# A change to a kernel

A Trainium2 kernel in raw Bass. Each change is traced through the code before it is run; then its result is given, and at the end why.

## The inputs

From the reference program:

~~~python
D_MODEL = 1024
BATCH = 1
SEQ = 256
DEPTH = 1
CHUNK = 64
Q_BLOCK = 128
D_A = D_MODEL // 2
N_A = 64
H_A = D_A // N_A
LORA_W = max(32, int(round(1.8 * D_A ** 0.5 / 32)) * 32)
LORA_A = max(32, int(round(1.8 * D_A ** 0.5 / 32)) * 32)
LORA_G = max(32, int(round(0.6 * D_A ** 0.8 / 32)) * 32)
LNX_EPS = 64e-5
D_B = D_MODEL // 2
HD_B = 64
H_B = D_B // HD_B
D_FF = ((8 * D_MODEL // 3 + 255) // 256) * 256
RMS_EPS = 1e-6
SHIFT_COLS = 3 * D_A + LORA_W + LORA_A + LORA_G
FOX_COLS = 3 * D_B + H_B
IN_COLS = SHIFT_COLS + FOX_COLS + 2 * D_MODEL
GRID_W = 64
CTX_LEN = 256
RET_HEADS = 4
RET_DK = 256
RET_DV = 512
RET_CHUNK = 128
FOURIER_GROUPS = 4
FOURIER_DG = 256
D_FF_2 = 2816
ROPE_BASE = 10000.0
EPS = 1e-6
N_MOD = 9
RET_QK = RET_HEADS * RET_DK
RET_V = RET_HEADS * RET_DV
FOURIER_W = FOURIER_GROUPS * FOURIER_DG
IN_COLS_2 = 2 * RET_QK + 2 * RET_V + FOURIER_W + 2 * D_MODEL
_drawn_inputs = setup_inputs
def setup_inputs(seed=0):
    out = dict(first_inputs(seed))
    for name, value in second_inputs(seed + 1).items():
        if name != "x":
            out[name + "_2"] = value
    return out
def setup_inputs(seed=0):
    import zlib
    import numpy as np
    out = dict(_drawn_inputs(seed))
    spreads = {}
    factors = {'rwkv_w_up': 8.0,
     'rwkv_a0': 5.093,
     'rwkv_k_k': 4.852,
     'rwkv_k_a': 3.773,
     'rwkv_lnx_g': 4.125,
     'rwkv_lnx_b': 8.0,
     'fox_q_norm': 7.586,
     'fox_k_norm': 8.0,
     'ffn2_norm': 2.987,
     'c_ctx_2': 3.62,
     'b_ada_2': 3.15,
     'norm_ffn1_2': 8.0,
     'norm_mix_2': 8.0,
     'ret_gn_w_2': 25.451,
     'norm_ffn2_2': 30.2,
     'norm_final_2': 8.094}
    for name, (base, spread) in spreads.items():
        noise = np.random.default_rng([zlib.crc32(name.encode()), seed]).standard_normal(out[name].shape)
        drawn = base * np.exp(spread * noise) if base else spread * noise
        out[name] = __import__('jax').numpy.asarray(drawn.astype(out[name].dtype))
    for name, factor in factors.items():
        out[name] = (out[name] * factor).astype(out[name].dtype)
    return out
~~~

## The kernel

This version passes the check below. Parts that the changes do not touch are left out, as marked.

~~~python
from contextlib import ExitStack
import numpy as np
import concourse.bass as bass
from concourse import mybir
F32 = mybir.dt.float32
F32R = mybir.dt.float32r
ALU = mybir.AluOpType
ACT = mybir.ActivationFunctionType
AX_X = mybir.AxisListType.X
P = 128
ROWS = 256
DM = 1024
KT = DM // P
# ... lines 14 to 19 left out
NC = ROWS // CH
RH, RDV = 4, 512
# ... lines 22 to 26 left out
PHASE = {}
def _phase(name, marks):
    PHASE[name] = len(MARKS)
# ... lines 30 to 43 left out
_phase("four_in", [1, 2] * 2)
# ... lines 45 to 58 left out
EVEN, ODD = ROWS // 2 + 2, ROWS // 2
BOTH = EVEN + ODD
# ... lines 61 to 93 left out
NORM = {n: k for k, n in enumerate(("na", "nb", "nf", "nc", "nd", "ng", "nh", "ni", "nj"))}
NORM_H = {n: k for k, n in enumerate(("na", "nb", "nc", "nf", "ne", "ng", "nh", "ni"))}
NORM_ACC = {n: k for k, n in enumerate(("na", "nb", "nf", "nc", "ng", "nh", "ni", "nj"))}
# ... lines 97 to 99 left out
for _name, _w in [("n1", 8), ("nm", 8), ("mu", 14), ("w0", 4), ("a0", 4), ("kk", 4), ("ka", 4), ("rk", 4),
                  ("lnxg", 4), ("lnxb", 4), ("fb", 1), ("qn", 1), ("kn", 1), ("n2", 8), ("nf", 8),
# ... lines 102 to 113 left out
def build(nc, stream, xin, params, consts, lora, bada, rope, dft, edge, iota, out):
    with ExitStack() as ctx:
        sems = {}
        def S(name):
            if name not in sems:
                sems[name] = ctx.enter_context(nc.semaphore(name))
            return sems[name]
# ... lines 121 to 142 left out
        NT = sb("NT", [P, KT, ROWS], D0 + 8192)
        NT2 = sb("NT2", [P, KT, ROWS], A0 + 49152)
# ... lines 145 to 162 left out
        LB = sb("LB", [P, RH, 4], off)
# ... lines 164 to 199 left out
        AR = sb("AR", [P, IT, NC, 2, CH], B2)
        BK = sb("BK", [P, IT, NC, 2, CH], C0)
        AV = sb("AV", [P, IT, NC, 2, CH], D0)
# ... lines 203 to 208 left out
        TTNK = sb("TTNK", [P, NC, 2, IT, CH], A0)
        TTR = sb("TTR", [P, NC, 2, IT, CH], A0 + 8192)
        X2 = sb("X2", [P, NC, 2, IT, CH], A0 + 16384)
        ZM = sb("ZM", [P, NC, IT, CH], A0 + 24576)
        BKR = sb("BKR", [P, NC, 2, IT, CH], A0 + 40960)
        AVR = sb("AVR", [P, NC, 2, IT, CH], A0 + 49152)
        WM = sb("WM", [P, NC, IT, CH], A0 + 57344)
# ... lines 216 to 218 left out
        GT = sb("GT", [P, NC - 1, IT, CH], A0 + 24576)
        ST = sb("ST", [P, NC, IT, CH], A0 + 36864)
# ... lines 221 to 235 left out
        RV = sb("RV", [P, 4, RH * RDV], A0 + 16384)
# ... lines 237 to 253 left out
        FX = [[sb(f"FX{q}{r}", [P, 512], o) for r, o in enumerate(oo)]
              for q, oo in enumerate(((A0 + 57408, A0 + 59456), (A0 + 61504, CON0 + CCOLS["lmask"][0] * 4)))]
        DFT = sb("DFT", [P, 2, BOTH + 8], B1)
        ZZ = sb("ZZ", [P, 8, BOTH], A0 + 49152)
        XS = sb("XS", [P, 2, 4, BOTH], A0, F32R)
# ... lines 259 to 266 left out
        M2_HI = sb("M2_HI", [P, KT, ROWS], A0, F32R)
        M2_LO = sb("M2_LO", [P, KT, ROWS], A0 + 8192, F32R)
        SG2 = sb("SG2", [P, 4, ROWS], A0 + 49152)
        MT2 = sb("MT2", [P, 2, 3, ROWS], A0 + 53248)
        PS = ctx.enter_context(nc.psum_tensor("PS", [P, 8, 512], F32))
        BK8 = [PS[:, i] for i in range(8)]
        ADAP = BK8[7]
        def gate_at(t):
            if t < 8:
                return G1[:, t]
            return G2[:, 2 * (t - 8) + 1] if t < 12 else G2[:, 2 * (t - 12)]
        def gate_psum(t):
            if t < 2:
# ... lines 280 to 290 stand in the diff
        NORM_BANK = dict(na=4, nb=3, nf=5, nc=2, nd=3, ng=3, nh=2, ni=2, nj=3)
        def sums(name):
            return BK8[NORM_BANK[name]][:, ROWS:ROWS + (4 if name == "nd" else 2)]
        def spread_of(name):
            return BK8[5][:, 0:512] if name == "nd" else BK8[NORM_BANK[name]][:, 0:ROWS]
        psum_ready = S("psum_ready")
        landed = [S(f"landed{i}") for i in range(RING)]
        hi_done, lo_done = S("hi_done"), S("lo_done")
        ada_used = S("ada_used")
        def raw(s):
            return RAW_OF[("w", s)]
        def split_hi(act, s, j=None, j0=0):
            if s >= NW:
                return
            u = raw(s)
            if s in FOLD:
                act.wait_ge(S("fold"), FOLD[s] + 1)
                act.wait_ge(psum_ready, MARK0[s - RING + 1])
                nc.scalar.activation(W_HI[s % RING][:], WSUM[:, FOLD[s] % 2], ACT.Copy).then_inc(hi_done, 1)
                return
            if j is None:
                act.wait_ge(landed[PLACE[u]], 16 * TURN[u])
                if s >= RING:
                    act.wait_ge(psum_ready, MARK0[s - RING + 1])
            else:
                act.wait_ge(landed[PLACE[u]], (j - j0) * 16 + 16 * TURN[u])
                act.wait_ge(psum_ready, (j - j0) * 12 + MARK0[s - RING + 1])
            nc.scalar.activation(W_HI[s % RING][:], RAW[PLACE[u]][:], ACT.Copy).then_inc(hi_done, 1)
# ... lines 319 to 330 left out
        def two(acc, w_hi, w_lo, x_hi, first, last=False):
# ... lines 332 to 338 left out
        def _(sp):
# ... lines 340 to 343 left out
            def free_raw(u, j=None, j0=0):
# ... lines 345 to 349 left out
                elif kind == "w":
# ... lines 351 to 376 left out
        def _(pool):
# ... lines 378 to 383 left out
            pool.dma_start(XC[:, 1], xin[1]).then_inc(S("ctx_in"), 16)
# ... lines 385 to 393 left out
            pool.wait_ge(S("d_arg"), RH)
            pool.dma_start(DFT[:], dft).then_inc(S("dft_in"), 16)
            pool.wait_ge(S("rscores"), RH)
# ... lines 397 to 399 left out
        def _(pe):
# ... lines 401 to 414 left out
            def norm(name, tmp=NT):
                for k in range(KT):
                    norm_sum(name, k, tmp)
# ... lines 418 to 441 left out
            def ffn(f, name, halves, h_name, then):
# ... lines 443 to 458 left out
                def up(t, s, j=None, j0=0):
# ... lines 460 to 483 left out
                    elif t == 0:
# ... lines 485 to 498 left out
                    for w in range(2):
                        for k in range(KT):
# ... lines 501 to 504 left out
                            elif halves == 1 and (t < FT - 1 or w == 0):
# ... lines 506 to 512 left out
                def down(i, s, j=None, j0=0):
# ... lines 514 to 536 left out
                    if i == 10 and then != "nd":
                        norm(then)
                def down_last(s):
# ... lines 540 to 542 left out
                    for q, t, part in ([(q, 0, None) for q in range(4)] + [(q, 1, False) for q in range(4)] + [(q, 1, True) for q in range(4)] +
# ... lines 544 to 552 left out
                        elif t == 0 and q < 12:
                            pe.wait_ge(S("main_added"), q - 3)
                        elif t == 0:
# ... lines 556 to 566 left out
                        if q == 9:
                            norm(then)
                        if q == 11:
                            norm_spread(then)
                if halves == 2:
                    pe.wait_ge(S("set_up"), 4)
                    pe.wait_ge(S("norm_h"), KT * NORM_H["nf"] + KT)
# ... lines 574 to 593 left out
            def cols(name, banks, rhs_hi, rhs_lo, n, out_sem, kt=KT, tiles=2, first=None, behind=None, only=None, free=None, within={}, tile0=0):
# ... lines 595 to 598 left out
                for s in units if only is None else [s0 + only]:
# ... lines 600 to 618 left out
                    for w, k in ([(w, k) for k in range(kt) for w in range(tiles)] if turns else
# ... lines 620 to 623 left out
                        elif k == 0 and tile >= len(banks):
# ... lines 625 to 660 left out
            def ada(n):
                for m in range(ada_at[0], min(ada_at[0] + n, ADA * 4)):
                    d, j = m // 4, m % 4
                    g, k = d // 4, 2 * (d % 4) + j // 2
                    u = RAW_OF[("a", d)]
                    if m == 0:
                        pe.wait_ge(S("sc_done"), 1)
                    if m % 4 == 0:
                        pe.wait_ge(landed[PLACE[u]], 16 * TURN[u])
                    z = MODR - 2 + MODR * k - 2 * g
                    last = nc.tensor.matmul(ADAP[MODR * j:MODR * (j + 1)], SCZ[:, z:z + MODR], RAW[PLACE[u]][:, j * 512:(j + 1) * 512],
                                            start=(m < 4), stop=(m >= ADA * 4 - 4))
                    if m % 4 == 3:
                        last.then_inc(ada_used, 1)
                ada_at[0] = min(ada_at[0] + n, ADA * 4)
# ... lines 676 to 686 left out
            ada(4)
            norm_spread("nb")
            ada(4)
            xh, xl = (lambda k: H_HI[:, 0, k]), (lambda k: H_LO[:, 0, k])
            cols("fox_qk", [4, 5, 6], xh, xl, ROWS, "fqk_out", first=("norm_hi", "norm_h", KT * NORM_H["nb"]),
                 behind={1: lambda: ada(4), 2: lambda: ada(4), 3: lambda: ada(4)})
# ... lines 693 to 722 left out
            ada(4)
# ... lines 724 to 734 left out
            ada(4)
# ... lines 736 to 741 left out
            ada(4)
# ... lines 743 to 745 left out
            ada(4)
# ... lines 747 to 749 left out
            ada(4)
            rwkv_unit(6)
            ada(4)
# ... lines 753 to 756 left out
            ada(4)
# ... lines 758 to 785 left out
                            last = product(i, 1, r, w, (w + r) % 2, 4 + r)
                    else:
                        for r in range(2):
                            product(i, 0, r, 1 - r, 0, 2)
                            product(i, 1, r, r, 0, 4 + r)
                        for r in range(2):
                            product(i, 0, r, 1 - r, 1, 3)
                        for r in range(2):
                            last = product(i, 1, r, 1 - r, 1, 4 + r)
                last.then_inc(S("tt"), 1)
            def gate(t, k0=0, k1=KT):
                s, w = PHASE["gates"] + t // 2, t % 2
                if k0 == 0:
# ... lines 799 to 805 stand in the diff
                sl = s % RING
                for k in range(k0, k1):
                    c = (w * KT + k) * P
                    last = three(gate_psum(t), W_HI[sl][:, c:c + P], W_LO[sl][:, c:c + P], xh(k), xl(k), k == 0, k == KT - 1)
                if k1 == KT:
                    last.then_inc(psum_ready, 1)
            pe.wait_ge(S("fv_out"), 2)
            gate(0, 0, 4)
            pe.wait_ge(S("bk_ready"), 1)
            pe.wait_ge(S("av_ready"), 1)
            turn(0, 0, BK)
            pe.wait_ge(S("bo_done"), 1)
            products(0)
            turn(0, 1, AV)
            for c in range(1, NC):
# ... lines 821 to 824 left out
            for c in range(NC):
# ... lines 826 to 834 left out
            def scores(h):
# ... lines 836 to 838 left out
                else:
                    pe.wait_ge(S("gate_out"), 2)
# ... lines 841 to 884 left out
            def z_step(n):
                lev, c = 1 + n // 2, 2 * (n % 2)
                pe.wait_ge(S("z_out"), NC + 2 * n)
                if lev == 1:
                    pe.wait_ge(S("xm_init"), c + 2)
                else:
                    pe.wait_ge(S("x_add"), NC * (lev - 2) + c + 2)
# ... lines 892 to 899 left out
            def x_step(n):
                lev, c = 1 + n // 2, 2 * (n % 2)
                pe.wait_ge(S("z_out"), NC + 2 * n + 2)
# ... lines 903 to 930 left out
            ada(4)
# ... lines 932 to 934 left out
            pe.wait_ge(S("gate_out"), 4)
            for n in range(10):
                x_step(n)
                if n < 9:
                    if n:
                        pe.wait_ge(S("gate_out"), min(n + 4, 11))
                    z_step(n + 1)
                if n < NH:
                    if n + 1 < NH:
                        scores(n + 1)
                    turn_probs(n)
                ada(4 if n % 2 else 8)
                gate(n + 4)
                if n < NH:
                    values(n)
            def fox(m):
                s, w = PHASE["fox_proj"] + m // 4, m % 4
                if w == 0:
# ... lines 953 to 962 stand in the diff
                    last = three(fox_psum(m), W_HI[sl][:, c:c + P], W_LO[sl][:, c:c + P], YB_HI[:, k], YB_LO[:, k], k == 0, k == 3)
                last.then_inc(psum_ready, 1)
            def sa_step(c):
                pe.wait_ge(S("x_add"), 4 * NC + c + 1)
                if c:
                    pe.wait_ge(S("state"), c)
                    pe.wait_ge(S("gt_out"), c)
                    pe.wait_ge(S("sa_even"), c)
                    pe.wait_ge(S("sa_odd"), c)
                for i in range(IT):
                    o = slice(i * CH, (i + 1) * CH)
                    for p0 in (0, CH):
                        last = nc.tensor.matmul(BK8[2][p0:p0 + CH, o], X2[p0:p0 + CH, c, 1, i], WM[p0:p0 + CH, c, i],
# ... lines 976 to 981 left out
            def gt_step(c):
                pe.wait_ge(S("x_add"), 4 * NC + c + 1)
# ... lines 984 to 998 left out
                last.then_inc(S("st"), 1)
            def y_step(c):
                pe.wait_ge(S("sa_even"), c + 1)
                pe.wait_ge(S("sa_odd"), c + 1)
                for i0, carried in ((0, False), (0, True), (1, True), (1, False)):
                    for i in (i0, i0 + 2):
                        for q in range(2):
                            p0 = CH * q
                            y = BK8[i // 2][p0:p0 + CH, (i % 2) * ROWS + c * CH:(i % 2) * ROWS + (c + 1) * CH]
                            if carried and c:
                                last = nc.tensor.matmul(y, ST[p0:p0 + CH, c, i], AR[p0:p0 + CH, i, c, 1], start=(i0 == 1), stop=(i0 == 0))
                            elif not carried:
                                last = nc.tensor.matmul(y, AVR[:, c, q, i], TTR[:, c, q, i], start=(i0 == 0 or c == 0), stop=(i0 == 1 or c == 0))
# ... lines 1012 to 1033 stand in the diff
            state_step(2)
            y_step(2)
            fox(1)
            sa_step(3)
            fox(2)
            y_step(3)
# ... lines 1040 to 1049 stand in the diff
            cols("rwkv_proj", [0, 1, 2, 3], lambda k: YA_HI[:, k], lambda k: YA_LO[:, k], ROWS, "oa_out", kt=4, tiles=4, first=("ya_split", 0),
                 behind={0: lambda: (ada(4), norm_spread("nf")), 1: lambda: ada(4)})
            pe.wait_ge(S("ob_out"), 8)
            cols("out", [4, 6, 3, 1], lambda k: M_HI[:, k], lambda k: M_LO[:, k], ROWS, "x_out1", first=("m_split", 0), behind={0: lambda: ada(4)})
            norm_sum("nc", 0)
            norm_sum("nc", 6)
            keep_clock(1, 0)
            norm_sum("nc", 7)
            keep_clock(1, 0)
            norm_spread("nc")
            keep_clock(2, 0)
            ffn(1, "ffn2", 1, "nc", "nd")
            ffn(2, "ffn3", 2, "ne", "ng")
            def ret_q_free(tile):
                if 2 <= tile < 6:
                    pe.wait_ge(S("down_added"), 256 + 3 + tile)
                elif tile >= 6:
                    pe.wait_ge(S("rq_out"), 4)
            cols("ret_q", [0, 1, 4, 5, 6, 7, 4, 5], xh, xl, ROWS, "rq_out", first=("norm_hi", "norm_h", KT * NORM_H["ng"]),
                 behind={1: lambda: norm("nh", NT3), 2: lambda: norm_spread("nh")}, free=ret_q_free)
# ... lines 1070 to 1075 left out
            def beside(n):
                if n < 4:
                    rows("four_in", 2, [(0, 0), (0, P)], [4, 5], "fx_out", only=n)
                else:
                    if n == 4:
                        pe.wait_ge(S("fx_out"), 4)
                    cols("ret_g", [4, 5], xh, xl, ROWS, "rg_out", only=n - 4)
            for h in range(RH + 1):
                if h < RH:
# ... lines 1085 to 1095 left out
                beside(2 * h)
# ... lines 1097 to 1099 left out
                if h < RH:
                    pe.wait_ge(S("pt_out"), h + 1)
                    if h == 0:
                        pe.wait_ge(S("rv_out"), 16)
                    for i in range(4):
                        for kt in range(4):
                            last = nc.tensor.matmul(BK8[2 + i // 2][:, (i % 2) * ROWS:(i % 2 + 1) * ROWS],
                                                    RV[:, kt, h * RDV + i * P:h * RDV + (i + 1) * P], PT[:, kt],
                                                    start=(kt == 0), stop=(kt == 3))
                    last.then_inc(S("pv_done"), 1)
                if h == RH:
                    beside(2 * h + 1)
                if h >= 1:
                    pe.wait_ge(S("tile_sum"), 2 * h)
                    nc.tensor.matmul(BK8[7][:, 0:ROWS], con("ones"), SQ[:, 0], start=True, stop=True).then_inc(S("rvar_sum"), 1)
                if h < RH:
# ... lines 1116 to 1134 stand in the diff
                    for k in range(2):
                        last = nc.tensor.matmul(BK8[g % 2][:, o:o + n], DFT[:, k, o:o + P], ZZ[:, 2 * g + k, o:o + n], start=(k == 0), stop=(k == 1))
                if g < 3:
                    last.then_inc(S("xm"), 1)
            for q in range(8):
                last = nc.tensor.matmul(BK8[1][0:4, BOTH:BOTH + EVEN], DFT[:, q % 2, BOTH + 3 - q // 2:BOTH + 7 - q // 2], ZZ[:, q, 0:EVEN], start=(q == 0), stop=(q == 7))
            last.then_inc(S("xm"), 1)
            def four(s):
                wait_unit(s)
                sl = s % RING
                for w in range(2):
                    m = 2 * FOLD[s] + w
                    if m >= 3:
                        pe.wait_ge(S("of_out"), m - 2)
# ... lines 1149 to 1182 left out
        def _(act):
# ... lines 1184 to 1186 left out
            def square(name, half, k, sem, v, tmp=NT):
                act.wait_ge(S(sem), v)
                A(tmp[:, k], XC[:, half, k], ACT.Square).then_inc(S("norm_sq"), 1)
# ... lines 1190 to 1192 left out
            def round_rows(name, half, k, shift=None, tmp=NT):
                act.wait_ge(S("norm_t"), KT * NORM_H[name] + k + 1)
                if shift is None:
                    ins = A(H_HI[:, half, k], tmp[:, k], ACT.Copy)
                else:
                    ins = A(H_HI[:, half, k], tmp[:, k], ACT.Identity, bias=MOD[:, shift[0] + k, shift[1]:shift[1] + 1])
                ins.then_inc(S("norm_hi"), 1)
            def ffn(f, name, halves, behind={}):
                n = halves * ROWS
                s0 = PHASE[name]
                def silu(t, mark, j=None, j0=0):
# ... lines 1204 to 1207 left out
                    if halves == 1:
                        gs = (0, 1, 1, 2)[f] * (2 * FT - 1) + 2 * t + 1
                        A(SILU[:, t % 2, ROWS:512], BK8[2 * (t % 2)][:, ROWS:512], ACT.Copy).then_inc(S("low_out"), 1)
                        if t < FT - 1:
                            act.wait_ge(psum_ready, mark + 1 if j is None else (j - j0) * 12 + mark + 1)
                            A(PROD[:, t % 2, ROWS:512], BK8[2 * (t % 2) + 1][:, ROWS:512], ACT.Copy).then_inc(S("low_out"), 1)
# ... lines 1214 to 1237 left out
                if halves == 2:
                    act.wait_ge(S("mod_tr"), 2)
                    A(MROWS[1][:], BK8[0], ACT.Copy).then_inc(S("mod_rows"), 1)
# ... lines 1241 to 1244 left out
            for k in range(KT):
                square("na", 0, k, f"x_in{k // 4}", 16)
# ... lines 1247 to 1255 left out
            for k in range(KT):
                square("nb", 0, k, "down_added", 80 + k + 1)
# ... lines 1258 to 1262 left out
            for t in range(8):
# ... lines 1264 to 1266 left out
                A((FQ, FK)[t // 4][:, t % 4], BK8[4 + t % 3][:, 0:ROWS], ACT.Copy).then_inc(S("fqk_out"), 1)
# ... lines 1268 to 1300 left out
            A(GG[:], pair(2), ACT.Copy).then_inc(S("gg_done"), 1)
# ... lines 1302 to 1330 left out
            A(AV[:, :, :, 0], AR[:, :, :, 0], ACT.Copy).then_inc(S("av_a"), 1)
            act.wait_ge(S("v_cen"), 1)
            A(AV[:, :, :, 1], pair(0).rearrange("p i (c t) -> p i c t", c=NC), ACT.Copy).then_inc(S("av_ready"), 1)
            for r in range(2):
                act.wait_ge(psum_ready, MARK0[PHASE["fox_v"]] + 2 + r)
                A(FV[:, r], BK8[5 + r], ACT.Copy).then_inc(S("fv_out"), 1)
            split_hi(act, PHASE["gates"] + 1)
            g0 = PHASE["gates"]
            def gate_copy(t):
                act.wait_ge(psum_ready, MARK0[g0] + t + 1)
                A(GRAW[:, t] if t < 8 else gate_at(t), gate_psum(t), ACT.Copy).then_inc(S("gate_out"), 1)
            def gate_out(t):
                act.wait_ge(psum_ready, MARK0[g0] + t + 1)
                A(gate_at(t), gate_psum(t), ACT.Sigmoid).then_inc(S("gate_out"), 1)
            def w_copy(c):
                act.wait_ge(S("w"), c + 1)
                A(WM[:, c].rearrange("p i v -> p (i v)"), BK8[c % 2][:, 0:ROWS], ACT.Copy).then_inc(S("w_out"), 1)
            for q in range(8):
                act.wait_ge(S("tr"), q + 1)
                A((BKR, AVR)[q % 2][:, q // 2].rearrange("p q i v -> p q (i v)"), PS[:, 0:2, 0:ROWS], ACT.Copy).then_inc(S("tr_out"), 1)
            w_copy(0)
            w_copy(1)
            act.wait_ge(S("tt"), NC)
# ... lines 1354 to 1359 left out
            A(MROWS[0][:], ADAP, ACT.Copy).then_inc(S("mod_rows"), 1)
# ... lines 1361 to 1373 left out
            gate_copy(3)
            for h in range(NH):
                if h % 2 == 0:
                    split_hi(act, g0 + 3 + h // 2)
                if h + 1 < NH:
                    soft(h + 1)
                act.wait_ge(S("prt"), h + 1)
                if h >= 2:
                    act.wait_ge(S("fox_o"), h - 1)
                A(PRT[:, h % 2].rearrange("p (r b q) -> p b r q", r=3, b=2), PS[:, 0:2, 0:3 * CH].rearrange("p b (r q) -> p b r q", r=3), ACT.Copy).then_inc(S("prt_out"), 1)
                gate_copy(h + 4)
                p0 = 64 * (h % 2)
                act.wait_ge(S("fox_o"), h + 1)
# ... lines 1387 to 1397 stand in the diff
                A(AVR[CH:P, c, 1].rearrange("p i v -> p (i v)"), BK8[2][CH:P, 0:ROWS], ACT.Copy).then_inc(S("sa_odd"), 1)
            sa_odd(0)
            for c in range(1, NC):
                act.wait_ge(S("gt"), c)
                A(GT[:, c - 1].rearrange("p i v -> p (i v)"), BK8[(6, 4, 5)[c - 1]][:, 0:ROWS], ACT.Copy).then_inc(S("gt_out"), 1)
            split_hi(act, PHASE["fox_proj"])
            gate_out(14)
            sa_odd(1)
            split_hi(act, PHASE["fox_proj"] + 1)
            gate_out(15)
            sa_odd(2)
            load_sqrt()
            split_hi(act, PHASE["rwkv_proj"])
# ... lines 1411 to 1420 stand in the diff
            split_hi(act, PHASE["out"])
            for m in range(KT):
                if m == 4:
                    split_hi(act, PHASE["rwkv_proj"] + 3)
                    act.wait_ge(S("norm_spread"), NORM["nf"] + 1)
                    A(RSF[:], spread_of("nf"), ACT.Copy).then_inc(S("rsf"), 1)
                act.wait_ge(S("m_sum"), m + 1)
                A(M_HI[:, m], gate_at(2 * m), ACT.Copy).then_inc(S("m_hi"), 1)
            def gates(name, dst, banks, out_sem, used_sem):
                s0 = PHASE[name]
                m0 = MARK0[s0]
                for t in range(16):
                    if t % 2 == 0:
                        split_hi(act, s0 + t // 2 + 2)
# ... lines 1435 to 1438 left out
            def out_square(phase, name, sem):
# ... lines 1440 to 1443 left out
                for k in range(4):
                    square(name, 0, k, sem, k + 1)
                split_hi(act, PHASE[phase] + 5)
                for k in range(4, KT):
                    square(name, 0, k, sem, k + 1)
# ... lines 1449 to 1452 left out
            def round_nf(k0):
                for k in range(k0, k0 + 4):
                    round_rows("nf", 1, k, (0, 1), NT2)
            ffn(1, "ffn2", 1, {2: lambda: round_nf(0), 3: lambda: round_nf(4)})
            for k in range(KT):
                square("nd", 0, k, "down_added", 168 + k + 1)
# ... lines 1459 to 1464 left out
            for k in range(KT):
                square("ng", 0, k, "main_added", k + 1)
            root("ng")
            for k in range(2):
                square("nh", 1, k, "down_added", 256 + k + 1, NT3)
            for k in range(KT):
                round_rows("ng", 0, k, (24, 0))
                if k < 6:
                    square("nh", 1, k + 2, "down_added", 256 + k + 3, NT3)
# ... lines 1474 to 1482 left out
            for h in range(RH):
                split_hi(act, s0 + h + 2)
                for w in range(2):
                    act.wait_ge(S("rk_x"), 2 * h + w + 1)
                    A(RK[:, 1, 2 * h + w], BK8[(2 * h + w) % 4][:, ROWS:512], ACT.Copy).then_inc(S("rk_out"), 1)
# ... lines 1488 to 1491 left out
            for q in range(4):
                split_hi(act, s0 + 2 * q + 2)
                split_hi(act, s0 + 2 * q + 3)
                for r in range(4):
                    act.wait_ge(psum_ready, MARK0[s0 + 2 * q + 1] + r + 1)
                    A(RV[:, r, 512 * q:512 * (q + 1)], BK8[[4, 5, 6, 7, 0, 1, 2, 3][(4 * q + r) % 8]], ACT.Copy).then_inc(S("rv_out"), 1)
            def beside(n):
                split_hi(act, PHASE["four_in"] + n + 2)
                beside_out(n)
            def beside_out(n):
                if n < 4:
                    for r in range(2 if n % 2 else 0):
                        act.wait_ge(psum_ready, MARK0[PHASE["four_in"] + n] + r + 1)
                        A(FX[n // 2][r][:], BK8[4 + r], ACT.Copy).then_inc(S("fx_out"), 1)
                    return
                for t in (2 * n - 8, 2 * n - 7):
                    if t >= 2:
                        act.wait_ge(S("rg_used"), t - 1)
                    act.wait_ge(psum_ready, MARK0[PHASE["ret_g"]] + t + 1)
                    A(SGG[:, t % 2], BK8[4 + t % 2][:, 0:ROWS], ACT.Silu).then_inc(S("rg_out"), 1)
            for h in range(RH + 1):
                if h < RH:
# ... lines 1514 to 1519 left out
                split_hi(act, PHASE["four_in"] + 2 * h + 2)
                if h == RH:
                    beside_out(2 * h)
                if h >= 1:
                    act.wait_ge(S("ro_c"), h)
                    A(SQ[:], RO[:, 4 * (h - 1):4 * h], ACT.Square).then_inc(S("rvar_in"), 1)
                if h < RH:
                    beside_out(2 * h)
                    act.wait_ge(S("pv_done"), h + 1)
                    A(RO[:, 4 * h:4 * h + 4], pair(2), ACT.Copy).then_inc(S("ro_out"), 1)
                if h >= 1:
                    act.wait_ge(S("rvar_sum"), h)
                    if h >= 2:
                        act.wait_ge(S("rn_rec"), h - 1)
                    A(RST[:, 0], BK8[7][:, 0:ROWS], ACT.Sqrt, scale=1.0 / RDV, bias=par("epsr")).then_inc(S("rvar_rt"), 1)
                if h < RH:
# ... lines 1536 to 1544 stand in the diff
                if s in FOLD:
                    for w in range(2):
                        m = 2 * FOLD[s] + w
                        if m >= 3:
                            act.wait_ge(S("of_out"), m - 2)
                        act.wait_ge(psum_ready, MARK0[s] + w + 1)
                        A(YE[:, m % 3], BK8[FOUR_BANK[0][m % 3]][:, EVEN:2 * EVEN], ACT.Copy)
                        A(YO[:, m % 3, 0:ODD], BK8[FOUR_BANK[1][m % 3]][:, ODD:2 * ODD], ACT.Copy).then_inc(S("yo_out"), 1)
                    return
                n = s - PHASE["ret_proj"] - (0 if s < PHASE["ret_proj2"] else 2)
                act.wait_ge(psum_ready, MARK0[s] + 1)
                A(OR[:, n], BK8[2 + n % 2][:, 0:ROWS], ACT.Copy).then_inc(S("or_out"), 1)
            for s in LATE_UNITS:
                split_hi(act, s + 2)
# ... lines 1559 to 1565 left out
            for k in range(KT):
                square("nj", 0, k, "down_added", 344 + k + 1)
            root("nj")
        @block.vector
        def _(dve):
# ... lines 1571 to 1576 left out
            def add_squares(name, k, tmp=NT):
                dve.wait_ge(S("norm_sq"), KT * NORM[name] + k + 1)
                if k > 1:
                    dve.wait_ge(S("norm_acc"), 5 * NORM_ACC[name] + k - 1)
                V.tensor_tensor(tmp[:, 0], tmp[:, 0], tmp[:, k], ALU.add).then_inc(S("norm_acc"), 1)
# ... lines 1582 to 1584 left out
            def rest(name, half, k, shift=None, tmp=NT):
                dve.wait_ge(S("norm_hi"), KT * NORM_H[name] + k + 1)
                hi = H_HI[:, half, k].bitcast(F32)
                if shift is None:
                    ins = V.tensor_tensor(H_LO[:, half, k], tmp[:, k], hi, ALU.subtract)
                else:
                    ins = V.scalar_tensor_tensor(out=H_LO[:, half, k], in0=tmp[:, k], scalar=MOD[:, shift[0] + k, shift[1]:shift[1] + 1],
# ... lines 1592 to 1596 left out
            def norm(name, half, gain, shift=None, tmp=NT):
                reciprocal(name)
                norm_rows(name, half, gain, shift, tmp)
            def norm_rows(name, half, gain, shift=None, tmp=NT, between=None):
# ... lines 1601 to 1605 left out
                for k in range(KT):
                    rest(name, half, k, shift, tmp)
# ... lines 1608 to 1621 left out
            def ffn(f, name, halves, gate, then, behind={}):
# ... lines 1623 to 1660 left out
                def add(i, ms, mark, j=None, j0=0):
                    for m in ms:
# ... lines 1663 to 1670 left out
                        if i == 10 and 2 <= m <= 6 and then != "nd":
                            add_squares(then, m - 1)
# ... lines 1673 to 1721 left out
            for k in range(1, 6):
                add_squares("na", k)
# ... lines 1724 to 1728 left out
            V.tensor_tensor(SQW[:, :, 3], par("nf", 0, 8), par("nf", 0, 8), ALU.mult).then_inc(S("set_up"), 1)
# ... lines 1730 to 1747 left out
            def out_add(name, banks, gate, sem, then, between={}):
                s0 = PHASE[name]
                for m in range(KT):
# ... lines 1751 to 1755 left out
                    for k in {5: (1, 2, 3), 6: (4, 5)}.get(m, ()):
                        add_squares(then, k)
# ... lines 1758 to 1765 left out
            def shift(t):
                dst = LOR[:, t] if t < 2 else (K_, R_, V_)[(t - 2) // 4][:, (t - 2) % 4]
                dve.wait_ge(S("pre_out"), t + 1)
                V.scalar_tensor_tensor(out=dst, in0=BK8[[6, 4, 5][t % 3]][:, 0:ROWS], scalar=OMU[:, t:t + 1], in1=PRE[:, t, 0:ROWS],
                                       op0=ALU.mult, op1=ALU.add).then_inc(S("shift_out"), 1)
# ... lines 1771 to 1778 left out
            shift(0)
            shift(1)
            inverse_root("fqk", P)
            split_lo(dve, r0 + 3)
            shift(2)
            shift(3)
# ... lines 1785 to 1794 left out
            shift(4)
            shift(5)
# ... lines 1797 to 1808 left out
            shift(6)
            shift(7)
# ... lines 1811 to 1816 left out
            shift(8)
            shift(9)
# ... lines 1819 to 1825 left out
            link(V.tensor_tensor_scan(STB[0:NH], F4[:], F3[:], 0.0, ALU.mult, ALU.add))
            V.tensor_copy(STB[CH:CH + NH], STB[0:NH]).then_inc(S("lf_cum"), 1)
            split_lo(dve, r0 + 7)
            dve.wait_ge(S("shift_out"), 10)
            for i in range(IT):
                last = V.scalar_tensor_tensor(out=TM2[:, i], in0=R_[:, i], scalar=par("rk", i), in1=K_[:, i],
                                              op0=ALU.mult, op1=ALU.mult)
            last.then_inc(S("bon_in"), 1)
            shift(10)
            shift(11)
            by_chunk = (lambda x: x.rearrange("p i (c t) -> p i c t", c=NC))
            dve.wait_ge(S("ex"), 3)
            dve.wait_ge(S("kk_norm"), 1)
# ... lines 1839 to 1848 stand in the diff
            V.tensor_tensor(BK[:, :, :, 0], by_chunk(KK[:]), by_chunk(LS[:]), ALU.mult).then_inc(S("bk_ready"), 1)
            split_lo(dve, g0)
            dve.wait_ge(S("stat_bc"), 2)
            V.scalar_tensor_tensor(out=FK[:], in0=pair(2), scalar=par("kn"), in1=FK[:], op0=ALU.mult, op1=ALU.mult).then_inc(S("fk_norm"), 1)
            dve.wait_ge(S("bon_sum"), 1)
            dve.wait_ge(S("shift_out"), 14)
            V.tensor_tensor(BO[:], V_, pair(2), ALU.mult).then_inc(S("bo_done"), 1)
            dve.wait_ge(S("tables_in"), 64)
            for c in range(NC):
                dve.wait_ge(S("tt"), c + 1)
                V.tensor_tensor(TTNK[:, c], PS[:, 2:4, 0:ROWS].rearrange("p q (i n) -> p q i n", n=CH),
                                con("tmask")[:, 0:CH].unsqueeze(1).unsqueeze(1).to_broadcast([P, 2, IT, CH]), ALU.mult).then_inc(S("tt_out"), 1)
                V.tensor_tensor(TTR[:, c], PS[:, 4:6, 0:ROWS].rearrange("p q (i n) -> p q i n", n=CH),
# ... lines 1862 to 1878 left out
            for c in range(0, NC, 2):
                V.tensor_tensor(X2[:, c, 1], TTNK[:, c, 0], con("l0t").unsqueeze(1).to_broadcast([P, IT, CH]), ALU.mult)
            for c in range(1, NC, 2):
# ... lines 1882 to 1892 left out
            V.tensor_tensor(X2[:, :, 1], X2[:, :, 1], con("eye").unsqueeze(1).unsqueeze(1).to_broadcast([P, NC, IT, CH]),
# ... lines 1894 to 1897 left out
            def z_mask(n):
                dve.wait_ge(S("z"), NC + n + 1)
# ... lines 1900 to 1905 left out
            dve.wait_ge(S("xm_init"), NC)
# ... lines 1907 to 1933 left out
                V.tensor_copy(AVR[0:CH, c, 0].rearrange("p i v -> p (i v)"), BK8[2][0:CH, 0:ROWS]).then_inc(S("sa_even"), 1)
            def state(c):
# ... lines 1936 to 1940 left out
                pc = PC[:].rearrange("p i (c t) -> p i c t", c=NC)[:, :, c, CH - 1:CH].to_broadcast([P, IT, CH])
                V.tensor_tensor(ST[:, c + 1], grow, pc, ALU.mult).then_inc(S("state"), 1)
            def ob(m):
                dve.wait_ge(psum_ready, MARK0[PHASE["fox_proj"]] + m + 1)
                V.tensor_tensor(gate_at(2 * m + 1), gate_at(2 * m + 1), fox_psum(m), ALU.mult).then_inc(S("ob_out"), 1)
            sa_even(0)
            state(0)
            dve.wait_ge(S("fo_out"), NH)
            link(V.tensor_copy(YB_HI[:], YB[:]))
            V.tensor_tensor(YB_LO[:], YB[:], YB_HI[:].bitcast(F32), ALU.subtract).then_inc(S("yb_split"), 1)
            sa_even(1)
            split_lo(dve, PHASE["fox_proj"])
            dve.wait_ge(S("state"), 1)
            state(1)
            sa_even(2)
            split_lo(dve, PHASE["fox_proj"] + 1)
            dve.wait_ge(S("state"), 2)
            state(2)
# ... lines 1959 to 1977 stand in the diff
            for h in range(2):
                two_ = slice(2 * h, 2 * h + 2)
                for i in (2 * h, 2 * h + 1):
                    last = V.scalar_tensor_tensor(out=YY[:, i], in0=YY[:, i], scalar=par("lnxg", i), in1=BO[:, i], op0=ALU.mult, op1=ALU.add)
                link(last)
                link(V.tensor_tensor(YY[:, two_], YY[:, two_], GG[:, two_], ALU.mult))
                link(V.tensor_copy(YA_HI[:, two_], YY[:, two_]))
                V.tensor_tensor(YA_LO[:, two_], YY[:, two_], YA_HI[:, two_].bitcast(F32), ALU.subtract).then_inc(S("ya_split"), 1)
                if h == 0:
                    ob(5)
            reciprocal("nf")
            split_lo(dve, PHASE["rwkv_proj"] + 1)
            ob(6)
            ob(7)
            split_lo(dve, PHASE["out"])
            for m in range(KT):
# ... lines 1994 to 1996 left out
                dve.wait_ge(S("ob_out"), m + 1)
# ... lines 1998 to 2005 left out
            norm("nc", 0, lambda k: par("n2", k))
            def scale_nf(k0):
                dve.wait_ge(S("rsf"), 1)
                for k in range(k0, k0 + 4):
                    scale("nf", 1, k, lambda k: GAIN[:, 1, k:k + 1], NT2, cols_=RSF[:])
            def rest_nf(k0):
                for k in range(k0, k0 + 4):
                    rest("nf", 1, k, (0, 1), NT2)
            ffn(1, "ffn2", 1, half_, "nd", {1: lambda: scale_nf(0), 2: lambda: scale_nf(4), 3: lambda: rest_nf(0), 4: lambda: rest_nf(4)})
            V.tensor_tensor(NFG[:], GAIN[:, 0], par("nf", 0, 8), ALU.mult)
# ... lines 2016 to 2031 left out
            for k in range(KT):
                scale("nd", 0, k, lambda k: par("nf", k), XC[:, 0], "nd_x", cols_=spread_of("nd")[:, 0:ROWS])
# ... lines 2034 to 2039 left out
            for m in range(KT):
# ... lines 2041 to 2045 left out
                if 2 <= m <= 6:
                    add_squares("ng", m - 1)
# ... lines 2048 to 2065 left out
            for k in range(1, 6):
                add_squares("nh", k, NT3)
# ... lines 2068 to 2100 left out
            for h in range(RH):
# ... lines 2102 to 2118 left out
            for h in range(RH):
# ... lines 2120 to 2138 left out
            def beside(n):
                split_lo(dve, PHASE["four_in"] + n + 2)
            def gate_out(n):
                if n < 4:
                    return
                for t in (2 * n - 8, 2 * n - 7):
                    dve.wait_ge(S("rg_out"), t + 1)
                    V.scalar_tensor_tensor(out=RO[:, t], in0=SGG[:, t % 2], scalar=par("gn", t), in1=RO[:, t],
                                           op0=ALU.mult, op1=ALU.mult).then_inc(S("rg_used"), 1)
            decay_arg(0)
            for h in range(RH + 1):
                if h < RH:
# ... lines 2151 to 2167 left out
                if h < RH - 1:
                    decay_arg(h + 1)
                if h < RH:
                    beside(2 * h)
# ... lines 2172 to 2176 left out
                if h >= 1:
                    dve.wait_ge(S("rvar_in"), h)
                    tile_sum(SQ)
                if h == RH:
                    beside(2 * h)
                gate_out(2 * h)
                if h == RH:
                    dve.wait_ge(S("pv_done"), RH)
                    dve.wait_ge(S("rg_used"), 8)
                    r_split(0)
                    r_split(1)
                if h >= 1:
                    dve.wait_ge(S("rvar_rt"), h)
                    V.reciprocal(RST[:, 1], RST[:, 0]).then_inc(S("rn_rec"), 1)
# ... lines 2191 to 2198 stand in the diff
            V.memset(YO[:], 0.0)
            gate_out(10)
            beside(11)
            for g in range(4):
                if g == 2:
                    gate_out(11)
                    dve.wait_ge(S("rg_used"), 16)
                    r_split(3)
                dve.wait_ge(S("xm"), g + 1)
                link(V.tensor_copy(X_HI[:, g], BK8[g % 2][:, 0:BOTH]))
                V.tensor_tensor(X_LO[:, g], BK8[g % 2][:, 0:BOTH], X_HI[:, g].bitcast(F32), ALU.subtract).then_inc(S("xm_out"), 1)
            V.tensor_copy(XE[:], BK8[1][0:4, BOTH:BOTH + EVEN]).then_inc(S("xm_out"), 1)
            def fold(n):
                a, b = (raw(PHASE[f"four{n // 2}"] + h) for h in range(2))
# ... lines 2213 to 2237 left out
            norm("ni", 0, lambda k: GAIN[:, 4, k:k + 1], (48, 0))
# ... lines 2239 to 2272 left out
def _stream(i):
# ... lines 2274 to 2290 left out
    def even_odd(x):
        return x.reshape(DM, RH, P, 2).transpose(0, 1, 3, 2).reshape(DM, DM)
# ... lines 2293 to 2302 left out
    ada = _ada_units(w["w_ada_2"][0])
    assert len(out) == NW and len(ada) == ADA + MACS
    return np.ascontiguousarray(np.stack([out[n] if kind == "w" else ada[n] for kind, n in ORDER] + ada[ADA:]))
def _params(i):
# ... lines 2307 to 2311 left out
    for name, key, n in (("n1", "ffn1_norm", 8), ("nm", "mix_norm", 8), ("w0", "rwkv_w0", 4), ("a0", "rwkv_a0", 4),
                         ("kk", "rwkv_k_k", 4), ("ka", "rwkv_k_a", 4), ("rk", "rwkv_r_k", 4), ("lnxg", "rwkv_lnx_g", 4),
                         ("lnxb", "rwkv_lnx_b", 4), ("n2", "ffn2_norm", 8), ("nf", "final_norm", 8),
# ... lines 2315 to 2370 left out
def _dft_table():
# ... lines 2372 to 2375 left out
    return np.ascontiguousarray(t.reshape(2, P, BOTH + 8).transpose(1, 0, 2)).astype(np.float32)
# ... lines 2377 to 2395 left out
~~~

## The check

Each version is built for the chip and then run in the instruction-level simulator with its race detector on. The run must end, and the outputs must be finite and agree with the reference within bounds. A version can fail by a data race, a semaphore race, a deadlock, NaN or inf, wrong values, a read of memory that it has not written, or a refusal by the build. The simulator fills memory that was never written with NaN and refuses most reads of bytes that still belong to an earlier tile.

## Change 1, to the kernel above

~~~diff
--- before.py
+++ after.py
@@ -280,11 +280,12 @@
                 return BK8[6][:, t * ROWS:(t + 1) * ROWS]
             if t < 4:
                 return BK8[2 + t][:, 0:ROWS]
-            if 11 <= t < 14:
+            if 11 <= t < 15:
                 return ADAP[:, 0:ROWS]
-            return BK8[2 + t % 2][:, ROWS:512] if t < 14 else BK8[6 - 2 * (t % 2)][:, 0:ROWS]
+            return BK8[2 + t % 2][:, ROWS:512] if t < 14 else BK8[4][:, 0:ROWS]
         def fox_psum(m):
-            return BK8[(5, 6, 4, 5, 6, 4, 6, 4)[m]][:, 0:ROWS]
+            return BK8[(5, 6, 4, 7, 6, 4, 7, 6)[m]][:, 0:ROWS]
+        DFT_BANK = (6, 2, 3, 0, 1, 7, 6, 2)
         FOUR_BANK = ((4, 5, 6), (0, 1, 7))
         def pair(b):
             return PS[:, b:b + 2].rearrange("p b (i n) -> p (b i) n", n=ROWS)
@@ -799,7 +800,7 @@
                     wait_unit(s)
                     if t == 11:
                         pe.wait_ge(S("mod_out"), 1)
-                    elif 12 <= t < 14:
+                    elif 12 <= t < 15:
                         pe.wait_ge(S("gate_out"), t)
                     elif 4 <= t < 11:
                         pe.wait_ge(S("z_out"), NC + 2 * min(t - 3, 9) + 2)
@@ -953,10 +954,10 @@
                     wait_unit(s)
                 if m == 0:
                     pe.wait_ge(S("yb_split"), 1)
-                if 1 <= m <= 2:
-                    pe.wait_ge(S("gate_out"), 14 + m)
-                elif m >= 3:
-                    pe.wait_ge(S("ob_out"), m - 2 if m < 6 else m - 1)
+                if m == 2:
+                    pe.wait_ge(S("gate_out"), 16)
+                elif m >= 4:
+                    pe.wait_ge(S("ob_out"), m - 2)
                 sl = s % RING
                 for k in range(4):
                     c = (w * 4 + k) * P
@@ -1012,22 +1013,18 @@
                 if c == NC - 1:
                     last.then_inc(S("y"), 1)
             pe.wait_ge(S("fo_out"), NH)
-            pe.wait_ge(S("gate_out"), 14)
             sa_step(0)
             for c in range(1, NC):
                 gt_step(c)
-            ada(4)
-            pe.wait_ge(S("gt_out"), NC - 1)
             gate(14, 0, 4)
             state_step(0)
             y_step(0)
-            ada(4)
             gate(14, 4, KT)
             sa_step(1)
+            pe.wait_ge(S("gt_out"), NC - 1)
             gate(15, 0, 4)
             state_step(1)
             y_step(1)
-            ada(4)
             gate(15, 4, KT)
             sa_step(2)
             fox(0)
@@ -1040,10 +1037,10 @@
             fox(3)
             stat((YS,), 2, "var", 4)
             fox(4)
+            pe.wait_ge(S("ob_out"), 1)
+            norm("nf", NT2)
             spread(2, "var")
             fox(5)
-            pe.wait_ge(S("ob_out"), 4)
-            norm("nf", NT2)
             fox(6)
             fox(7)
             ada(4)
@@ -1116,19 +1113,19 @@
                     beside(2 * h + 1)
             pe.wait_ge(S("dft_in"), 16)
             for q in range(8):
-                if q == 1:
+                if q == 5:
                     pe.wait_ge(S("rvar_rt"), RH)
-                if q >= 2:
-                    pe.wait_ge(S("zz_out"), q - 1)
+                if q >= 6:
+                    pe.wait_ge(S("zz_out"), q - 5)
                 for k in range(2):
-                    last = nc.tensor.matmul(BK8[6 + q % 2][:, 0:BOTH], FX[q // 4][k][:, q % 4 * P:(q % 4 + 1) * P], DFT[:, k, 0:BOTH],
+                    last = nc.tensor.matmul(BK8[DFT_BANK[q]][:, 0:BOTH], FX[q // 4][k][:, q % 4 * P:(q % 4 + 1) * P], DFT[:, k, 0:BOTH],
                                             start=(k == 0), stop=(k == 1))
                 last.then_inc(S("zz"), 1)
             beside(10)
             for g in range(4):
                 if g == 2:
                     beside(11)
-                pe.wait_ge(S("zz_out"), 2 * g + 2)
+                pe.wait_ge(S("zz_out"), max(2 * g + 2, 4 + g))
                 if g >= 2:
                     pe.wait_ge(S("xm_out"), g - 1)
                 for o, n in ((0, EVEN), (EVEN, ODD)):
@@ -1387,11 +1384,11 @@
                 A(YB[p0:p0 + 64, h // 2], BK8[0][p0:p0 + 64, ROWS:2 * ROWS], ACT.Copy).then_inc(S("fo_out"), 1)
             split_hi(act, g0 + 7)
             act.wait_ge(S("scores"), NH)
+            gate_out(12)
             A(G1[:], GRAW[:], ACT.Sigmoid).then_inc(S("gate_sig"), 1)
             odd = G2[:].rearrange("p (c a) n -> p c a n", a=2)[:, :, 1]
-            act.wait_ge(S("gate_out"), 12)
+            act.wait_ge(S("gate_out"), 13)
             A(odd, odd, ACT.Sigmoid).then_inc(S("gate_sig"), 1)
-            gate_out(12)
             gate_out(13)
             def sa_odd(c):
                 act.wait_ge(S("sa"), c + 1)
@@ -1411,10 +1408,12 @@
             for k in range(4):
                 square("nf", 1, k, "ctx_in", 16, NT2)
             sa_odd(3)
+            for k in range(4, 6):
+                square("nf", 1, k, "ctx_in", 16, NT2)
             act.wait_ge(S("y"), 1)
             A(YS[:], pair(0), ACT.Square).then_inc(S("stat_in"), 1)
             stat_root("var", 2, 1.0 / 64, par("epsl", rows=64))
-            for k in range(4, KT):
+            for k in range(6, KT):
                 square("nf", 1, k, "ctx_in", 16, NT2)
             root("nf")
             split_hi(act, PHASE["rwkv_proj"] + 1)
@@ -1536,9 +1535,10 @@
                     beside(2 * h + 1)
             for q in range(8):
                 if q == 2:
-                    beside(2 * RH + 1)
+                    beside_out(2 * RH + 1)
                 act.wait_ge(S("zz"), q + 1)
-                A(ZZ[:, q], BK8[6 + q % 2][:, 0:BOTH], ACT.Copy).then_inc(S("zz_out"), 1)
+                A(ZZ[:, q], BK8[DFT_BANK[q]][:, 0:BOTH], ACT.Copy).then_inc(S("zz_out"), 1)
+            split_hi(act, PHASE["four_in"] + 2 * RH + 3)
             beside(10)
             beside(11)
             def proj_out(s):
@@ -1839,10 +1839,10 @@
             V.scalar_tensor_tensor(out=AR[:, :, :, 0], in0=by_chunk(KK[:]), scalar=-1.0, in1=by_chunk(TMP[:]),
                                    op0=ALU.mult, op1=ALU.mult).then_inc(S("ar_a"), 1)
             split_lo(dve, r0 + 8)
+            shift(12)
+            shift(13)
             dve.wait_ge(S("stat_bc"), 2)
             V.scalar_tensor_tensor(out=FQ[:], in0=pair(0), scalar=par("qn"), in1=FQ[:], op0=ALU.mult, op1=ALU.mult).then_inc(S("fq_norm"), 1)
-            shift(12)
-            shift(13)
             V.tensor_tensor(AR[:, :, :, 1], by_chunk(R_), by_chunk(PC[:]), ALU.mult)
             V.tensor_tensor(BK[:, :, :, 1], by_chunk(K_), by_chunk(LS[:]), ALU.mult)
             link(V.tensor_tensor(KK[:], KK[:], AA[:], ALU.mult))
@@ -1959,19 +1959,19 @@
             dve.wait_ge(S("gate_sig"), 2)
             dve.wait_ge(S("gate_out"), 16)
             ob(0)
+            for k in range(1, 4):
+                add_squares("nf", k, NT2)
             sa_even(3)
             ob(1)
+            for k in range(4, 6):
+                add_squares("nf", k, NT2)
             split_lo(dve, PHASE["rwkv_proj"])
             dve.wait_ge(S("stat_in"), 4)
             link(V.tensor_copy(YY[:], pair(0)))
             ob(2)
             ob(3)
             inverse_root("var")
-            for k in range(1, 4):
-                add_squares("nf", k, NT2)
             ob(4)
-            for k in range(4, 6):
-                add_squares("nf", k, NT2)
             dve.wait_ge(S("stat_bc"), STAT["var"] + 1)
             dve.wait_ge(S("bo_bias"), 1)
             link(V.tensor_tensor(YY[:], YY[:], pair(2), ALU.mult))
@@ -2191,8 +2191,11 @@
                     dve.wait_ge(S("rn_rec"), h)
                     V.tensor_tensor(ro, ro, RST[:, 1].unsqueeze(1).to_broadcast([P, 4, ROWS]), ALU.mult).then_inc(S("rn_done"), 1)
                     dve.wait_ge(S("rn_done"), h)
+                if h == RH:
+                    gate_out(2 * h + 1)
                 beside(2 * h + 1)
-                gate_out(2 * h + 1)
+                if h < RH:
+                    gate_out(2 * h + 1)
             dve.wait_ge(S("rg_used"), 12)
             r_split(2)
             beside(10)
~~~

### Trace

1. The diff in order.
- `gate_psum`: gate 14 moves from bank 6 to ADAP (bank 7, columns 0:256). Gate 15 stays in bank 4.
- `fox_psum`: banks become (5,6,4,7,6,4,7,6). `DFT_BANK` = (6,2,3,0,1,7,6,2).
- `gate`: t=14 now also waits `gate_out`. `fox` has new waits.
- PE: the `gate_out` 14 wait before `sa_step(0)` and three `ada(4)` calls go. The `gt_out` wait moves down. `norm("nf")` moves ahead of `spread`.
- The DFT loop on PE and ACT gets new banks and waits. One `split_hi` moves after the loop, and DVE `gate_out(9)` moves ahead of `beside(9)`.
- ACT: `gate_out(12)` moves up, and squares 4 and 5 of "nf" move up.
- DVE: shifts 12 and 13 precede FQ, and the "nf" `add_squares` move up.

2. Are the removed `ada(4)` calls needed? `A(MROWS[0][:], ADAP, ...)` stands before `gate_copy(3)` on ACT. PE waits `gate_out` 4 before the n loop. Gate 11 waits `mod_out` and then overwrites ADAP, as do gates 12 and 13. An `ada` still adding after that would mix into gate data. `ada_at[0] = min(..., ADA * 4)` makes further calls empty, so these are empty too, and so is the `ada(4)` after `fox(7)`, which matters because fox 6 now uses bank 7.

3. Gate 14 in bank 7: gate 13 was there, and it is read by `gate_out(13)`, which raises `gate_out` to 14. The new `elif 12 <= t < 15` waits for 14 on the first half (`k0 == 0`).

4. `gate_out(12)` earlier on ACT: it writes `G2[:, 0]`, while `odd` covers G2 indices 1, 3, 5, 7, so the bytes are disjoint. The wait of 13 covers the copies of 8 to 11. GRAW 0..7 are covered because gate 12's matmul waited `gate_out` 12. PE gate 13 waits 13, which `gate_out(12)` supplies without needing gate 13. No cycle arises.

5. The removed `gate_out` 14 before `sa_step(0)`: that step writes bank 2, columns 0:256. The last gate there is t=10, and gate 12 waited `gate_out` 12, past `gate_copy(10)`. `gate_out(12)` and `gate_out(13)` read bank 7 only. `fo_out` NH covers the ACT reads of banks 0 and 1. The removed wait ordered nothing about `x_add`, which `sa_step` and `gt_step` wait on themselves.

6. `gt_out` moved: the gt banks are 6, 4, 5. Gate 14 no longer touches bank 6. Gate 15 (bank 4) follows `pe.wait_ge(S("gt_out"), NC - 1)`, as do fox 0 (bank 5) and fox 1 (bank 6). Does an earlier reader use GT? `sa_step(1)` waits `gt_out` 1 itself. `y_step(0)` reads AVR and TTR. The body of `state_step` is left out.

7. Fox waits, by bank:
- m=2 (bank 4, gate 15): `gate_out` 16.
- m=3 (bank 7, gate 14): same wait, earlier on PE.
- m=4 (bank 6, fox 1): `ob_out` 2.
- m=5 (bank 4, fox 2): 3.
- m=6 (bank 7, fox 3): 4.
- m=7 (bank 6, fox 4): 5.

Each `ob_out` value is exactly previous user + 1. "out" on banks 4 and 6 follows `ob_out` 8.

8. Early `norm("nf")`: sums go to bank 5, columns 256:258, whose last user is fox 0. `ob_out` 1 covers it, and no later fox uses bank 5. Can it hang? It needs squares 6 and 7, which ACT issues after `stat_root("var")`. That needs PE `stat`, already issued. `add_squares` 1..5 now precede `stat_in` on DVE, and fox 4 needs only `ob(1)`. `spread` then needs `inverse_root`, which DVE reaches without `norm`. The order closes.

9. NT2 and AVR both start at A0+49152 and each take 8192 bytes. NT2 tile k overlays AVR chunk k//2, half k%2, so squares 4 and 5 overwrite chunk 2. They follow `sa_odd(3)`, which waits `sa` 4, that is `sa_step(3)`. PE issues `y_step(2)` before it, and the Trainium skill's TensorE page says matmuls complete in program order. Chunk 2 has been read. Tiles 6 and 7 (chunk 3) still follow `y`. DVE's `sa_even(3)` writes chunk 3 half 0, ahead of square 6 through `y`.

10. DVE shifts 12 and 13 ahead of FQ: they need `pre_out` 13 and 14 and write V_ tiles 2 and 3. `split_lo(dve, r0 + 8)` already precedes them. FQ reads pair(0), which PE later overwrites for `v_cen`. Formerly `shift_out` 14 implied FQ was done. Whether the `v_cen` matmuls wait `fq_norm` or only `shift_out` stands in lines left out, as does the dependence of unit 6 on FQ. No printed line shows a failure, so this stays a risk.

11. DFT banks: q0 is bank 6, as before. q1 and q2 are banks 2 and 3, holding head 3's values, read by ACT's RO copy. PE's `tile_sum` 8 wait follows `rvar_in` 4 and so `ro_c` 4, which follows that copy. q3 and q4 are banks 0 and 1; the scores' consumer ends at `pt_out` 4, waited on at h=3 (its code is left out). q5 is bank 7 behind `rvar_rt` RH. q6 (bank 6) waits `zz_out` 1 and q7 (bank 2) waits 2.

12. The xm loop writes banks 0 and 1. g=0 waits max(2,4)=4, covering q3 in bank 0. g=1 waits 5, covering q4 in bank 1. g=2 waits 6 and g=3 waits 8. The XE columns 258:388 of bank 1 follow 8. `four` and `ret_proj` on 7, 6, 2, 3 come later still.

13. Moved `split_hi(four_in+11)`: DVE `beside(9)` probably stalls on it until ACT ends its q loop. Does ACT need DVE meanwhile? `beside_out(9)` (t=10, 11) needs `rg_used` 9 and 10, which DVE `gate_out(8)` supplied. DVE `gate_out(9)` now runs first, on `rg_out` 11 and 12 from q==2. PE's eight products need only `dft_in`, `rvar_rt` and `zz_out`. Unit 11 is first used at g==2, so g=0 and g=1 do not block it. Split order 10, 11, 12 is kept.

14. Weighing: every new bank reuse has a wait matching its last reader. The riskiest visible access is squares 4 and 5 over AVR chunk 2, closed by `act.wait_ge(S("sa"), c + 1)` in `sa_odd(3)`. The remaining doubt is pair(0) after the shift reorder, in unprinted lines; if it failed it would be a race on banks 0 and 1. The forecast is a pass.

Verdict before the run: it passes the check (chance of passing: 77 in 100).

### Result

The version passed the check. It also gave the right result on a Trainium2 chip.

## Why change 1 passed

A near version failed with a data race:

~~~text
RaceCondition: Single-core race (core 0)
WRITE(NT2_65) without proper synchronization with prior op WRITE(AVR_117) which is DVE instruction #486, but this WRITE is only synchronized with DVE instructions through #485.
Prior Instruction I-10460 : DVE TensorCopy wait:S[sa]>=3 out=[dt.float32@AVR_117_set+1024:[[2048, 64], [1, 256]]] in=[dt.float32@PS_set+1024:[[4096, 64], [1, 256]]]  update:S[sa_even]++1
Current Instruction I-8778 : ACT Activation wait:S[ctx_in]>=16 out=[dt.float32@NT2_65_set+1024:[[2048, 128], [1, 256]]] in=[dt.float32@XC_59_set+3072:[[4096, 128], [1, 256]], 0, 1, 0] func=ActivationFunctionType.Square  update:S[norm_sq]++1
~~~

From that version to this one:

~~~diff
--- before.py
+++ after.py
@@ -1406,10 +1406,14 @@
             load_sqrt()
             split_hi(act, PHASE["rwkv_proj"])
-            for k in range(KT):
+            for k in range(4):
                 square("nf", 1, k, "ctx_in", 16, NT2)
             sa_odd(3)
+            for k in range(4, 6):
+                square("nf", 1, k, "ctx_in", 16, NT2)
             act.wait_ge(S("y"), 1)
             A(YS[:], pair(0), ACT.Square).then_inc(S("stat_in"), 1)
             stat_root("var", 2, 1.0 / 64, par("epsl", rows=64))
+            for k in range(6, KT):
+                square("nf", 1, k, "ctx_in", 16, NT2)
             root("nf")
             split_hi(act, PHASE["rwkv_proj"] + 1)
@@ -1956,8 +1960,10 @@
             dve.wait_ge(S("gate_out"), 16)
             ob(0)
-            for k in range(1, 6):
+            for k in range(1, 4):
                 add_squares("nf", k, NT2)
             sa_even(3)
             ob(1)
+            for k in range(4, 6):
+                add_squares("nf", k, NT2)
             split_lo(dve, PHASE["rwkv_proj"])
             dve.wait_ge(S("stat_in"), 4)
~~~

The change was most easily broken where "nf" squares 4 and 5 move ahead of `act.wait_ge(S("y"), 1)`. `NT2` and `AVR` both start at `A0 + 49152`, 8192 bytes each, so tile k lies on `AVR` chunk k//2, half k%2.

The near version ran `for k in range(KT)` before `sa_odd(3)`. Its message names the pair. The ACT Square writes `NT2` at element 1024, which is 4 × 256, so k = 4. The DVE copy waits `sa` 3 and writes `AVR` at element 1024, which is 2 × 512: `sa_even(2)`, chunk 2, half 0. ACT's latest related wait there was `sa` 3 in `sa_odd(2)`, which releases the DVE copy too and orders neither after the other.

Here squares 4 and 5 follow `sa_odd(3)`, whose `act.wait_ge(S("sa"), c + 1)` needs 4. PE reaches `sa_step(3)` only past `pe.wait_ge(S("sa_even"), c)` with c = 3, so `sa_even(2)` is finished. PE also issues `y_step(2)`, the printed reader of chunk 2, earlier (the body of `state_step` is left out, but `state_step(2)` is issued earlier still), and TensorE matmuls complete in program order (a Trainium skill rule). Squares 6 and 7 stay behind `y`. The deciding rule, that a tile laid over other engines' live bytes needs a semaphore chain from their last writer and reader, comes from the code and the message.

The trace in hindsight. Step 9 decided it: it found the overlay and the `sa` 4 wait. It argued from the reader `y_step(2)`; the message's pair is the writer `sa_even(2)`, which the `sa_even` waits in `y_step(2)` and `sa_step(3)` also cover. 

Step 2 infers empty `ada` calls from placement, since `ADA` is not printed. Step 8 assumes what the unprinted body of `norm_sum` waits for. Step 10's FQ doubt and step 11's `pt_out` link rest on left-out lines, and step 13's "probably stalls" is a guess. The simulator found no race or hang in these places; the chip run gave the right result, without showing which unseen wait does the work.

To carry over. When writes into a buffer that overlays another are moved earlier, map each tile to the bytes below it and check that the waits before it imply both the final write and the final read there; a wait that also releases that final writer is not enough.
